# A change to a kernel

A Trainium2 kernel in raw Bass. Each change is traced through the code before it is run; then its result is given, and at the end why.

## The inputs

From the reference program:

~~~python
D_MODEL = 2048
BATCH = 1
SEQ = 256
DEPTH = 1
N_ATTN_HEADS = 8
HEAD_DIM = 128
D_ATTN = N_ATTN_HEADS * HEAD_DIM
D_CONV = D_MODEL - D_ATTN
D_MIX = D_ATTN + D_CONV
D_IN = 3 * D_ATTN + 2 * D_CONV
DILATED_BRANCHES = ((128, 1), (512, 4), (2048, 16))
BLK = 128
CONV_WIDTH = 31
D_FF = ((-(-8 * D_MODEL // 3) + 255) // 256) * 256
D_PLE = 256
EPS = 1e-6
kernel_name = "hymba_dilated_attn_conformer_conv_hybrid"
_drawn_inputs = setup_inputs
def setup_inputs(seed: int = 0) -> dict:
    key = jax.random.key(seed)
    ks = jax.random.split(key, 20)
    def nrm(k, shape, scale):
        return jax.random.normal(k, shape, jnp.float32) * scale
    def gain(k, n):
        return 1.0 + 0.02 * jax.random.normal(k, (DEPTH, n), jnp.float32)
    return {
        "x": nrm(ks[0], (BATCH, SEQ, D_MODEL), 1.0),
        "p": nrm(ks[1], (DEPTH, BATCH, SEQ, D_PLE), 1.0),
        "g_mix": gain(ks[2], D_MODEL),
        "w_in": nrm(ks[3], (DEPTH, D_MODEL, D_IN), D_MODEL ** -0.5),
        "w_dw": nrm(ks[4], (DEPTH, CONV_WIDTH, 1, D_CONV), CONV_WIDTH ** -0.5),
        "b_dw": nrm(ks[5], (DEPTH, D_CONV), 0.02),
        "g_conv_ln": gain(ks[6], D_CONV),
        "b_conv_ln": nrm(ks[7], (DEPTH, D_CONV), 0.02),
        "w_out": nrm(ks[8], (DEPTH, D_MIX, D_MODEL), D_MIX ** -0.5),
        "g_ffn": gain(ks[9], D_MODEL),
        "w_gate": nrm(ks[10], (DEPTH, D_MODEL, D_FF), D_MODEL ** -0.5),
        "w_up": nrm(ks[11], (DEPTH, D_MODEL, D_FF), D_MODEL ** -0.5),
        "w_down": nrm(ks[12], (DEPTH, D_FF, D_MODEL), D_FF ** -0.5),
        "g_ple": gain(ks[13], D_MODEL),
        "w_pgate": nrm(ks[14], (DEPTH, D_MODEL, D_MODEL), D_MODEL ** -0.5),
        "b_pgate": nrm(ks[15], (DEPTH, D_MODEL), 0.02),
        "w_ple": nrm(ks[16], (DEPTH, D_PLE, D_MODEL), D_PLE ** -0.5),
        "g_final": 1.0 + 0.02 * jax.random.normal(ks[17], (D_MODEL,), jnp.float32),
    }
def setup_inputs(seed=0):
    import zlib
    import numpy as np
    out = dict(_drawn_inputs(seed))
    spreads = {}
    factors = {'g_mix': 5.547,
     'b_dw': 10.19,
     'g_conv_ln': 18.975,
     'b_conv_ln': 19.963,
     'g_ffn': 4.358,
     'g_ple': 64.0,
     'b_pgate': 64.0,
     'g_final': 8.0}
    for name, (base, spread) in spreads.items():
        noise = np.random.default_rng([zlib.crc32(name.encode()), seed]).standard_normal(out[name].shape)
        drawn = base * np.exp(spread * noise) if base else spread * noise
        out[name] = __import__('jax').numpy.asarray(drawn.astype(out[name].dtype))
    for name, factor in factors.items():
        out[name] = (out[name] * factor).astype(out[name].dtype)
    return out
~~~

## The kernel

This version passes the check below. Parts that the changes do not touch are left out, as marked.

~~~python
import math
import concourse.bass as bass
from concourse import mybir
from contextlib import ExitStack
F32 = mybir.dt.float32
F32R = mybir.dt.float32r
I32 = mybir.dt.int32
ALU = mybir.AluOpType
ACT = mybir.ActivationFunctionType
AX = mybir.AxisListType
P = 128
T = 256
# ... lines 13 to 19 left out
CC = D_CONV // P
TAPS = 31
PAD = TAPS - 1
D_FF = 5632
FP = D_FF // NP
D_PLE = 256
EPS = 1e-6
SCALE = float(DH) ** -0.5
NEG = -1e30
LN2, LN3 = math.log(2.0), math.log(3.0)
IN0 = 0
IN_PANELS = ["cv0", "cg0", "cv1", "cg1", "q0", "k0", "v0", "q1", "k1", "v1"]
IN_COLUMN = {"q": 0, "k": D_ATTN, "v": 2 * D_ATTN, "cv": 3 * D_ATTN, "cg": 3 * D_ATTN + D_CONV}
PAIRED = 16
VALUE_COLUMN, GATE_COLUMN = IN_COLUMN["cv"], IN_COLUMN["cg"]
X_TURN_AT = {1: 2, 2: 5, 3: 9}
X_SPLIT_AT = {1: 0, 2: 5, 3: 9}
SMALL_AT, RB_AT = 12, 15
WO_A = IN0 + 8 * len(IN_PANELS)
WO_B = WO_A + 8
WO_C = WO_B + 8
FFN0 = WO_C + 16
# ... lines 42 to 48 stand in the diff
PER_LOOP = DOWN_AT + 8
LOOP_SLOTS = 7
S_QUADS = [i for i in range(QUADS) if QUAD_KINDS[i] == "S"]
S_FIRST, S_LAST = S_QUADS[0], S_QUADS[-1]
PLE0 = LOOP0 + PER_LOOP * LOOPS
DOWN0 = PLE0 + 4
PG0 = DOWN0 + 8
END = PG0 + 32
WARM_UPS = (6, 1, 3)
RB1_AT = FFN0 + 5
NORMAL_AT = [RB1_AT + 1 + i // 2 for i in range(QUADS)]
A_AT = [max(RB1_AT + 2 + i, FFN0 + 2 * i + 3) for i in range(QUADS - 1)] + [LOOP0 - 1]
S_GROUPS = [S_QUADS[n:n + 2] for n in range(0, len(S_QUADS), 2)]
X_SUMS_AT = [NORMAL_AT[group[-1]] for group in S_GROUPS]
S_AT = [NORMAL_AT[group[-1]] + 1 for group in S_GROUPS]
RAW = 4
SLOTS = 4
AHEAD = SLOTS
LAST = END - 8
LAST_PIECES = [(0, slice(0, NP)), (1, slice(0, NP // 2)), (1, slice(NP // 2, NP))]
OUT_GAIN = [(0, slice(3 * NP, D)), (1, slice(7 * D // 8, D))]
OUT_VECTOR = [(0, slice(0, 2 * NP)), (1, slice(0, NP)), (1, slice(NP, 2 * NP))]
# ... lines 71 to 81 left out
CONV_STEPS = [(19, 48), (48, 66), (67, 84)]
# ... lines 83 to 86 left out
MEAN_AT, VAR_AT, SPREAD_AT = 85, 88, 89
# ... lines 88 to 90 left out
def lo_count(m, it=0):
    return sum(by_pool(i) == by_pool(m) for i in range(m + 1)) + PER_LOOP * it
def taps_done(g, m):
    first, end = CONV_STEPS[g]
    weights = [1 if any(a - 2 <= i <= a + 2 for a in SCORES_AT.values()) else 2 for i in range(first, end)]
    return (TAPS - 1) * len(CONV_CHUNKS[g]) * sum(weights[:m - first]) // sum(weights)
def in_loop(m):
    return LOOP0 <= m < PLE0
def loop_unit(m):
    j = (m - LOOP0) % PER_LOOP
    if j >= DOWN_AT:
        return "D", (j - DOWN_AT) // 2, j % 2
    i = max(q for q in range(QUADS) if QUAD_AT[q] <= j)
    return QUAD_KINDS[i], i, j - QUAD_AT[i]
def splits_at(m):
    ahead = {LAST - 4: (0, 1), LAST - 3: (2, 3), LAST - 2: (4, 5), LAST - 1: (6,), LAST: (7,)}
    if m >= LAST - AHEAD:
        return [LAST + i for i in ahead.get(m, ())]
    return [m + AHEAD]
def hybrid_decoder_layer(nc, x, p, g_mix, w_in, w_dw, b_dw, g_conv_ln, b_conv_ln, w_out, g_ffn,
# ... lines 111 to 118 left out
    with ExitStack() as ctx:
# ... lines 120 to 123 left out
        w_raw = sb("w_raw", [P, RAW, 4, NP])
# ... lines 125 to 186 left out
        p1_sum, p5_sum, u2_sum, u3_sum = (sums[:, i] for i in range(4))
        w_sum = part(7168, 8, NP)
        gate_p = part(0, TT, NP)
        pw = part(1024, TT, D)
        b_rows = part(5120, D)
        gf_rows = part(7168, D)
        def x_norm(i):
            return w_sum[:, i].rearrange("p (k t) -> p k t", k=2)
        def s_raw(g):
            first = 2 * (g % 2)
            return sums[:, first:first + len(S_GROUPS[g])].rearrange("p n (s t) -> p n s t", s=4)
        def s_parts(n, count=1):
            return tuple(o[:, 4 + 2 * n:4 + 2 * (n + count)].rearrange("p (n a) (b t) -> p n (a b) t", a=2, b=2)
                         for o in (oT_hi, oT_lo))
        def a_parts(i):
            if i == QUADS - 1:
                return a_last[:, 0:2], a_last[:, 2:4]
            return nT_hi[:, 2 * i:2 * i + 2], nT_lo[:, 2 * i:2 * i + 2]
        ps = [ctx.enter_context(nc.psum_tensor(f"ps{i}", [P, NP], F32)) for i in range(8)]
        LOW = [(ps[0], ps[1]), (ps[2], ps[3])]
        HIGH = [(ps[4], ps[5]), (ps[6], ps[7])]
# ... lines 208 to 214 stand in the diff
        def conv_sum(c):
            bank = ps[4] if c < 2 else ps[5]
            return bank[:, (c % 2) * T:(c % 2 + 1) * T]
        last_banks = [HIGH[1][0], HIGH[1][1], LOW[1][0]]
        def pair_of(q):
            if q == 2:
                return HIGH[1]
            return LOW[q % 2] if q < Q_DOWN else HIGH[q % 2]
        spare_hi = oT_hi[:, :, :].rearrange("p (s k a) t -> p s k (a t)", k=2, a=2)
        spare_lo = oT_lo[:, :, :].rearrange("p (s k a) t -> p s k (a t)", k=2, a=2)
        def slot_of(m):
            if LAST <= m < LAST + 4:
                return spare_hi[:, m - LAST], spare_lo[:, m - LAST]
            if in_loop(m):
                n = (m - LOOP0) % PER_LOOP % LOOP_SLOTS
                if n == 4:
                    return w_more[:, 0:2], w_more[:, 2:4]
                if n > 4:
                    return w_extra[:, n - 5, 0:2], w_extra[:, n - 5, 2:4]
                return w_hi[:, n], w_lo[:, n]
            return w_hi[:, m % SLOTS], w_lo[:, m % SLOTS]
        def source_of(m):
            if not in_loop(m):
                return w_raw[:, (m // 2) % RAW, 2 * (m % 2):2 * (m % 2) + 2]
            kind, i, unit = loop_unit(m)
            raw = w_raw[:, i % RAW]
# ... lines 241 to 247 left out
        def slot_back(m):
            j = (m - LOOP0) % PER_LOOP
            if j >= LOOP_SLOTS:
                return LOOP_SLOTS
            return PER_LOOP - max(k for k in range(PER_LOOP) if k % LOOP_SLOTS == j) + j
        def slot_free(engine, m, it=0):
# ... lines 254 to 257 left out
            elif LOOP0 + SLOTS <= m < LOOP0 + LOOP_SLOTS:
                engine.wait_ge(half_done, FFN0)
            elif in_loop(m) and m >= LOOP0 + LOOP_SLOTS:
                engine.wait_ge(half_done, m - slot_back(m) + 1 + PER_LOOP * it)
            elif PLE0 <= m < PLE0 + SLOTS:
                engine.wait_ge(half_done, m - PER_LOOP % LOOP_SLOTS + 1)
            elif m >= SLOTS:
                engine.wait_ge(half_done, m - SLOTS + 1)
        raw_ready = [sem(f"raw_ready{i}") for i in range(RAW)]
        quad_ready = [sem(f"quad_ready{i}") for i in range(RAW)]
        w_sum_ready = sem("w_sum_ready")
        x_joined, x_normal, s_step, s_hi_ready, s_ready = sem("x_joined"), sem("x_normal"), sem("s_step"), sem("s_hi_ready"), sem("s_ready")
        a_hi_ready, a_ready = sem("a_hi_ready"), sem("a_ready")
        product_copied, combined, h_seeded, h_back, rb2_ready = sem("product_copied"), sem("combined"), sem("h_seeded"), sem("h_back"), sem("rb2_ready")
        raw_first = [sem(f"raw_first{i}") for i in range(4)]
        raw_value = [sem(f"raw_value{i}") for i in range(RAW)]
        raw_gate = [sem(f"raw_gate{i}") for i in range(RAW)]
# ... lines 275 to 281 left out
        hi_ready, lo_ready, lo_ready_pool = sem("hi_ready"), sem("lo_ready"), sem("lo_ready_pool")
# ... lines 283 to 300 left out
        swish_ready, act_ready, actT_turned, actT_hi_ready, actT_ready = sem("swish_ready"), sem("act_ready"), sem("actT_turned"), sem("actT_hi_ready"), sem("actT_ready")
# ... lines 302 to 307 left out
        def _(sp):
            def slot_split(n, it=0):
                if n >= RAW:
                    last = 2 * (n - RAW) + 1
                    if by_pool(last):
                        sp.wait_ge(lo_ready, lo_count(last - 1))
                        sp.wait_ge(lo_ready_pool, lo_count(last))
                    else:
                        sp.wait_ge(lo_ready, lo_count(last, it))
            def load(n, src, it=0, dst=None):
                slot_split(n, it)
                sp.dma_start(w_raw[:, n % RAW] if dst is None else dst, src).then_inc(raw_ready[n % RAW], 16)
            def load_x(at, count, x_sem):
                sp.dma_start(h[:, :, at:at + count], x_rows[:, :, at:at + count]).then_inc(x_sem, 16)
            def load_value(n):
                slot_split(n)
                sp.dma_start(w_raw[:, n % RAW, 0:2], w_in_v[:, 2 * n:2 * n + 2, VALUE_COLUMN:VALUE_COLUMN + NP]).then_inc(raw_value[n % RAW], 16)
            def load_gate(n):
                sp.dma_start(w_raw[:, n % RAW, 2:4], w_in_v[:, 2 * n:2 * n + 2, GATE_COLUMN:GATE_COLUMN + NP]).then_inc(raw_gate[n % RAW], 16)
            load_x(0, NP // 2, x_first)
            for i, column in enumerate((VALUE_COLUMN, VALUE_COLUMN, GATE_COLUMN, GATE_COLUMN)):
                if i == 2:
                    load_x(NP // 2, NP // 2, x_loaded[0])
                sp.dma_start(w_raw[:, 0, i], w_in_v[:, i % 2, column:column + NP]).then_inc(raw_first[i], 16)
# ... lines 332 to 335 left out
                load_value(n)
                load_gate(n)
                if n in (2, 4):
                    load_x((n // 2 + 1) * NP, NP, x_loaded[n // 2 + 1])
            n = PAIRED // 2
            for panel in IN_PANELS[2:]:
                column = IN_COLUMN[panel[:-1]] + NP * int(panel[-1])
                for k in range(4):
                    if n == PAIRED // 2:
                        for at, v, rows in ((G_FFN, g_ffn, KC), (G_PLE, g_ple, KC), (B_DW, b_dw, CC),
                                            (G_LN, g_conv_ln, CC), (B_LN, b_conv_ln, CC)):
                            sp.dma_start(par_raw[at:at + rows, :], v[0].rearrange("(r c) -> r c", c=P)).then_inc(small_loaded, 16)
                        sp.dma_start(taps_raw[0:TAPS, :], w_dw[0, :, 0, :]).then_inc(small_loaded, 16)
                        sp.dma_start(p_raw[:, :, :], p_rows).then_inc(small_loaded, 16)
                    load(n, w_in_v[:, 4 * k:4 * k + 4, column:column + NP])
                    n += 1
            for blocks in ((0,), (1,), (2, 3)):
                for c in range(4):
                    for k in blocks:
                        load(n, w_out_v[:, 4 * k:4 * k + 4, c * NP:(c + 1) * NP])
                        n += 1
            def load_quad(i, cols):
                raw = w_raw[:, i % RAW]
                sp.dma_start(raw[:, 0:4:3], w_gate_v[:, 2 * i:2 * i + 2, cols]).then_inc(quad_ready[i % RAW], 16)
                sp.dma_start(raw[:, 1:3], w_up_v[:, 2 * i:2 * i + 2, cols]).then_inc(quad_ready[i % RAW], 16)
            def quad_split(i, it):
                sp.wait_ge(lo_ready, lo_count(LOOP0 + QUAD_AT[i] + 1, it))
            def down_split(c, it):
                sp.wait_ge(lo_ready, lo_count(LOOP0 + DOWN_AT + 2 * c + 1, it))
            def load_down(c, rows):
                sp.dma_start(w_raw[:, c], w_down_v[:, rows, c * NP:(c + 1) * NP]).then_inc(raw_ready[c], 16)
            for i in range(QUADS):
                slot_split(n)
                load_quad(i, slice(0, NP))
                n += 1
            for i in range(RAW):
                slot_split(n)
                load_quad(i, slice(NP, 2 * NP))
                n += 1
            def feed_forward(it, last):
                for i in range(RAW, QUADS):
                    quad_split(i - RAW, it)
                    load_quad(i, bass.ds(it * NP + NP, NP))
                for c in range(4):
                    quad_split(c + RAW, it)
                    load_down(c, bass.ds(it * 4, 4))
                if not last:
                    for i in range(RAW):
                        down_split(i, it)
                        load_quad(i, bass.ds(it * NP + 2 * NP, NP))
            feed_forward(0, False)
            with sp.Fori(1, LOOPS - 1) as it:
                feed_forward(it, False)
            feed_forward(LOOPS - 1, True)
            n = PLE0 // 2
            for c in range(2):
                down_split(n % RAW, LOOPS - 1)
                sp.dma_start(w_raw[:, n % RAW].rearrange("p (k f) n -> p k (f n)", f=2),
                             w_ple_v[:, :, 2 * c * NP:2 * (c + 1) * NP]).then_inc(raw_ready[n % RAW], 16)
                n += 1
            for c in range(4):
                if c < 2:
                    down_split(n % RAW, LOOPS - 1)
                else:
                    slot_split(n)
                sp.dma_start(w_raw[:, n % RAW], w_down_v[:, 4 * LOOPS:4 * LOOPS + 4, c * NP:(c + 1) * NP]).then_inc(raw_ready[n % RAW], 16)
                n += 1
            sp.wait_ge(half_done, PLE0)
            sp.dma_start(b_rows, b_pgate[0].partition_broadcast(P)).then_inc(rows_loaded, 16)
            sp.dma_start(gf_rows, g_final.partition_broadcast(P)).then_inc(rows_loaded, 16)
            for c in range(4):
                for k in range(4):
                    load(n, w_pgate_v[:, 4 * k:4 * k + 4, c * NP:(c + 1) * NP])
                    n += 1
            for t in range(TT):
                for i, (tile, cols) in enumerate(OUT_GAIN):
                    if tile == t:
                        sp.wait_ge(y_gain_ready, i + 1)
                        sp.dma_start(out_rows[:, t, cols], h[:, t, cols]).then_inc(gain_stored[i], 16)
                for i, (tile, cols) in enumerate(OUT_VECTOR):
                    if tile == t:
                        sp.wait_ge(y_vector_ready, i + 1)
                        sp.dma_start(out_rows[:, t, cols], h[:, t, cols]).then_inc(vector_stored[i], 16)
            for stored in gain_stored + vector_stored + scalar_stored:
                sp.wait_ge(stored, 16)
        @block.gpsimd
        def _(pool):
# ... lines 423 to 436 left out
            def split_lo(m):
# ... lines 438 to 440 left out
                nc.gpsimd.tensor_tensor(w_lo[:, m % SLOTS], w_raw[:, (m // 2) % RAW, rows],
# ... lines 442 to 472 left out
            for i in range(6, QUADS):
# ... lines 474 to 485 left out
        def _(sc):
            def split_hi(m, it=0):
                if m < PAIRED:
                    sc.wait_ge((raw_gate if m % 2 else raw_value)[(m // 2) % RAW], 16 * (m // 2 // RAW + 1) - (16 if m // 2 % RAW == 0 else 0))
                elif m < FFN0:
                    sc.wait_ge(raw_ready[(m // 2) % RAW], 16 * (m // 2 // RAW + 1 - PAIRED // 2 // RAW))
                elif m < LOOP0:
                    sc.wait_ge(quad_ready[(m // 2) % RAW], 32 * ((m - FFN0) // 2 // RAW + 1))
                elif m < PLE0:
                    e = (m - LOOP0) // PER_LOOP
                    kind, i, unit = loop_unit(m)
                    if kind == "D":
                        sc.wait_ge(raw_ready[i], 16 * ((FFN0 - PAIRED) // 2 // RAW + e + 1) + 16 * it)
                    elif kind == "P" or unit < 2:
                        sc.wait_ge(quad_ready[i % RAW], 32 * (2 + 2 * e + i // 4 + 1) + 64 * it)
                    else:
                        sums_before = 3 * (len(S_QUADS) * e + S_QUADS.index(i))
                        sc.wait_ge(w_sum_ready, sums_before + (1 if unit == 2 else 3) + 3 * len(S_QUADS) * it)
                else:
                    sc.wait_ge(raw_ready[(m // 2) % RAW], 16 * ((FFN0 - PAIRED) // 2 // RAW + LOOPS + (m - PLE0) // 2 // RAW + 1))
# ... lines 506 to 569 left out
            def step(m):
# ... lines 571 to 635 left out
                if m in (SPREAD_AT + 1, SPREAD_AT + 2):
                    first = 4 * (m - SPREAD_AT - 1)
                    for c in range(first, first + 4):
# ... lines 639 to 653 left out
            def swish_of(done):
                sc.wait_ge(half_done, done)
                for t in range(TT):
                    nc.scalar.activation(swish[:, t], LOW[0][t][:, :], ACT.Silu, scale=rstd[:, 1, t:t + 1]).then_inc(swish_ready, 1)
            def seed(c, it, first):
# ... lines 659 to 662 left out
                else:
                    sc.wait_ge(h_back, 2 * (c - 1) + 8 * it)
                if c < 2 and not first:
                    sc.wait_ge(h_back, 8 * it - 8 + 2 * (c + 1))
                for t in range(TT):
                    nc.scalar.activation(DOWN_BANKS[c][t][:, :], h[:, t, c * NP:(c + 1) * NP], ACT.Copy).then_inc(h_seeded, 1)
            def read_back(c, it):
                sc.wait_ge(half_done, LOOP0 + DOWN_AT + 2 * (c + 1) + PER_LOOP * it)
                for t in range(TT):
                    nc.scalar.activation(h[:, t, c * NP:(c + 1) * NP], DOWN_BANKS[c][t][:, :], ACT.Copy).then_inc(h_back, 1)
            def act_hi(banks, j):
                sc.wait_ge(actT_turned, j + 1)
                for i in range(2):
                    ins = nc.scalar.activation(oT_hi[:, 2 * i:2 * i + 2], banks[i][:, :].rearrange("p (k t) -> p k t", k=2), ACT.Copy)
                ins.then_inc(actT_hi_ready, 1)
            def a_hi(i):
                sc.wait_ge(x_normal, i + 1)
                if i < QUADS - 1:
                    sc.wait_ge(half_done, FFN0 + 2 * i + 2)
                nc.scalar.activation(a_parts(i)[0], x_norm(i), ACT.Copy).then_inc(a_hi_ready, 1)
            def s_hi(g):
                sc.wait_ge(s_step, 4 * g + 4)
                nc.scalar.activation(s_parts(2 * g, len(S_GROUPS[g]))[0], s_raw(g), ACT.Copy).then_inc(s_hi_ready, 1)
            def sigmoid_gate(c):
                for t in range(TT):
                    sc.wait_ge(gate_in, 2 * c + t + 1)
                    nc.scalar.activation(gate_p[:, t], gate_p[:, t], ACT.Sigmoid).then_inc(gate_p_ready, 1)
            for m in range(IN0, LOOP0):
                step(m)
# ... lines 692 to 698 stand in the diff
                    if m == S_AT[g]:
                        s_hi(g)
                split_hi(m + AHEAD)
            for m in range(LOOP0 + SLOTS, LOOP0 + LOOP_SLOTS):
# ... lines 703 to 708 stand in the diff
                        act_hi(ACT_BANKS, it)
                    if t == QUAD_AT[S_LAST + 1]:
                        sc.wait_ge(half_done, LOOP0 + t + PER_LOOP * it)
                        nc.scalar.activation(p1_sum, P1[:, :], ACT.Copy).then_inc(product_copied, 1)
                        nc.scalar.activation(p5_sum, P5[:, :], ACT.Copy).then_inc(product_copied, 1)
                        seed(0, it, first)
                    if t == DOWN_AT - 1:
                        seed(1, it, first)
                    if t in (DOWN_AT + 1, DOWN_AT + 3, DOWN_AT + 5):
                        done = (t - DOWN_AT) // 2
                        read_back(done, it)
                        if done < 2:
                            seed(done + 2, it, first)
                    if t == DOWN_AT:
                        sc.wait_ge(combined, 3 + 8 * it)
                        nc.scalar.activation(swish[:, 0], swish[:, 0], ACT.Silu).then_inc(swish_ready, 1)
                    if t == DOWN_AT + 2:
                        sc.wait_ge(combined, 5 + 8 * it)
                        nc.scalar.activation(swish[:, 1], swish[:, 1], ACT.Silu).then_inc(swish_ready, 1)
                    m = LOOP0 + t + LOOP_SLOTS
                    if not last or t + LOOP_SLOTS < PER_LOOP:
                        split_hi(m, it)
                    elif t + LOOP_SLOTS - PER_LOOP < SLOTS:
                        split_hi(PLE0 + t + LOOP_SLOTS - PER_LOOP)
                read_back(3, it)
            feed_forward(0, False, True)
            with sc.Fori(1, LOOPS - 1) as it:
                feed_forward(it, False)
            feed_forward(LOOPS - 1, True)
# ... lines 738 to 779 left out
        def _(ve):
            def split_lo(m, it=0):
                ve.wait_ge(hi_ready, m + 1 + PER_LOOP * it)
                slot_free(ve, m, it)
                hi, lo = tiles_of(m)
                nc.vector.tensor_tensor(lo, source_of(m), hi.bitcast(F32), ALU.subtract).then_inc(lo_ready, 1)
            def split_lo_first(m, k):
# ... lines 787 to 790 left out
                nc.vector.tensor_tensor(w_lo[:, m, k], w_raw[:, 0, 2 * m + k], w_hi[:, m, k].bitcast(F32),
                                        ALU.subtract).then_inc(lo_ready if k else lo_first, 1)
# ... lines 793 to 811 left out
            def add_panel(q, c, done, it=0):
                ve.wait_ge(half_done, done + PER_LOOP * it)
# ... lines 814 to 817 left out
            def conv_ops(m):
                for g, (first, end) in enumerate(CONV_STEPS):
                    if first <= m < end:
# ... lines 821 to 967 left out
            def first_swiglu():
                ve.wait_ge(half_done, LOOP0)
# ... lines 970 to 973 left out
            def act_lo(banks, j):
# ... lines 975 to 978 left out
                ins.then_inc(actT_ready, 1)
# ... lines 980 to 983 left out
            def a_lo(i):
                ve.wait_ge(a_hi_ready, i + 1)
                hi, lo = a_parts(i)
                nc.vector.tensor_tensor(lo, x_norm(i), hi.bitcast(F32), ALU.subtract).then_inc(a_ready, 1)
            def x_sums(g):
                first, end = S_GROUPS[g][0], S_GROUPS[g][-1] + 1
                x = w_sum[:, first:end].rearrange("p n (k t) -> p n k t", k=2)
# ... lines 991 to 1003 left out
            def weight_sums(at, e, i, it=0):
                n = len(S_QUADS) * e + S_QUADS.index(i)
                done = 3 * len(S_QUADS) * it
                raw = w_raw[:, i % RAW]
                if at == 0:
                    ve.wait_ge(quad_ready[i % RAW], 32 * (2 + 2 * e + i // 4 + 1) + 64 * it)
                    if n:
                        ve.wait_ge(lo_ready, lo_count(LOOP0 + PER_LOOP * ((n - 1) // len(S_QUADS)) + QUAD_AT[S_QUADS[(n - 1) % len(S_QUADS)]] + 3, it))
                    else:
                        ve.wait_ge(a_ready, 4)
                        ve.wait_ge(s_step, 4 * len([g for g in S_GROUPS if g[0] < 4]))
                    nc.vector.tensor_tensor(w_sum[:, 0:2], raw[:, 1:3], raw[:, 0:2], ALU.subtract).then_inc(w_sum_ready, 1)
                else:
                    ve.wait_ge(w_sum_ready, 3 * n + 1 + done)
                    nc.vector.tensor_tensor(w_sum[:, 2], raw[:, 2], w_sum[:, 0], ALU.subtract).then_inc(w_sum_ready, 1)
                    ve.wait_ge(w_sum_ready, 3 * n + 2 + done)
                    nc.vector.tensor_tensor(w_sum[:, 3], raw[:, 3], w_sum[:, 2], ALU.subtract).then_inc(w_sum_ready, 1)
            def combine(dst, a, b):
                nc.vector.tensor_tensor(dst, a, b, ALU.add).then_inc(combined, 1)
            for m in range(IN0, LOOP0):
                step(m)
                if m == RB1_AT:
                    ve.wait_ge(rb_spread, 2)
                    nc.vector.tensor_copy(rb[:, :], LOW[1][0][:, 0:T]).then_inc(rb2_ready, 1)
                for i in range(QUADS):
                    if m == NORMAL_AT[i]:
                        normalise(i)
                for g in range(len(S_GROUPS)):
                    if m == X_SUMS_AT[g]:
                        x_sums(g)
                if m == LOOP0 - 1:
# ... lines 1035 to 1041 stand in the diff
                    if m == S_AT[g]:
                        s_lo(g)
                if not by_pool(m + AHEAD) and m < LOOP0 - 1:
                    split_lo(m + AHEAD)
            for m in range(LOOP0 + SLOTS, LOOP0 + LOOP_SLOTS):
                if m == LOOP0 + SLOTS + 2:
                    act_lo(ACT_BANKS, 0)
# ... lines 1049 to 1054 stand in the diff
                        act_lo(ACT_BANKS, it)
                    if t == QUAD_AT[S_LAST + 1] + 1:
                        ve.wait_ge(product_copied, 2 + 2 * it)
                        combine(u2_sum, p1_sum, P6[:, :])
                        ve.wait_ge(combined, 1 + 8 * it)
                        combine(u3_sum, u2_sum, P7[:, :])
                    if t == DOWN_AT:
                        ve.wait_ge(half_done, LOOP0 + t + PER_LOOP * it)
                        combine(swish[:, 0], p1_sum, P2[:, :])
                        ve.wait_ge(combined, 3 + 8 * it)
                        combine(p1_sum, p5_sum, P3[:, :])
                        combine(swish[:, 1], u3_sum, P4[:, :])
                        combine(act[:, 1], u3_sum, SPARE[:, :])
                    if t == DOWN_AT + 1:
                        ve.wait_ge(combined, 6 + 8 * it)
                        combine(act[:, 0], u2_sum, p1_sum)
                        combine(act[:, 1], act[:, 1], p5_sum)
                    if t == DOWN_AT + 3:
                        ve.wait_ge(combined, 8 + 8 * it)
                        ve.wait_ge(swish_ready, 4 + 2 * it)
                        for tile in range(TT):
                            ins = nc.vector.tensor_tensor(act[:, tile], act[:, tile], swish[:, tile], ALU.mult)
# ... lines 1077 to 1086 stand in the diff
                    elif t + LOOP_SLOTS - PER_LOOP < SLOTS:
                        split_lo(PLE0 + t + LOOP_SLOTS - PER_LOOP)
            feed_forward(0, False, True)
            with ve.Fori(1, LOOPS - 1) as it:
                feed_forward(it, False)
            feed_forward(LOOPS - 1, True)
            def gate_logits(c, t, cols, bank):
                nc.vector.scalar_tensor_tensor(gate_p[:, t, cols], bank, rstd[:, 2, t:t + 1],
                                               b_rows[:, c * NP + cols.start:c * NP + cols.stop], ALU.mult, ALU.add).then_inc(gate_in, 1)
            def gate_input(c):
                if c:
                    ve.wait_ge(h_ready, c)
                else:
                    ve.wait_ge(rows_loaded, 32)
                    ve.wait_ge(rstd_ready, 4)
                for t in range(TT):
                    gate_logits(c, t, slice(0, NP), pair_of(Q_PG + c)[t][:, :])
            def gated_input(c):
                cols = slice(c * NP, (c + 1) * NP)
                for t in range(TT):
                    ve.wait_ge(gate_p_ready, 2 * c + t + 1)
                    nc.vector.tensor_tensor(gate_p[:, t], gate_p[:, t], pw[:, t, cols], ALU.mult).then_inc(gated, 1)
# ... lines 1109 to 1112 left out
            for m in range(PLE0, END):
                if m == PLE0 + 1:
                    act_lo(HIGH[0], LOOPS)
                for c in range(4):
                    if m == DOWN0 + 2 * (c + 1):
                        ve.wait_ge(h_back, 8 * (LOOPS - 1) + 2 * (c + 1))
# ... lines 1119 to 1174 left out
        def _(pe):
            def arrived(m, it=0):
                pe.wait_ge(lo_ready_pool if by_pool(m) else lo_ready, lo_count(m, it))
            def add_tokens_by_columns(m, banks, x_hi, x_lo, last, it):
                arrived(m, it)
                hi, lo = slot_of(m)
                for k in range(2):
                    for t in range(TT):
# ... lines 1183 to 1185 left out
                        ins = nc.tensor.matmul(banks[t][:, :], x_lo[:, k, rows], hi[:, k], start=False, stop=last and k == 1, skip_group_check=True)
                ins.then_inc(half_done, 1)
            def tokens_by_columns(m, banks, x_hi, x_lo, first, last, it=0):
                arrived(m, it)
                hi, lo = slot_of(m)
                for k in range(2):
                    for t in range(TT):
                        rows = slice(t * P, (t + 1) * P)
                        start, stop = first and k == 0, last and k == 1
# ... lines 1195 to 1198 left out
            def first_column(m, k):
# ... lines 1200 to 1208 left out
                pe.wait_ge(lo_ready if k else lo_first, m + 1)
# ... lines 1210 to 1212 left out
            def columns_by_tokens(m, banks, x_hi, x_lo, first, last):
                arrived(m)
                s = m % SLOTS
                for k in range(2):
                    for c in range(4):
                        dst = banks[c // 2][:, (c % 2) * T:(c % 2 + 1) * T]
                        cols = slice(c * P, (c + 1) * P)
                        start, stop = first and k == 0 and c % 2 == 0, last and k == 1
# ... lines 1221 to 1358 left out
                pe.wait_ge(act_ready, j + 1)
                turn(act, 0, banks).then_inc(actT_turned, 1)
            def gate_and_up(m):
                arrived(m)
                s = m % SLOTS
                i, k = divmod(m - FFN0, 2)
                for f in range(2):
                    for t in range(TT):
                        dst = (LOW[0], HIGH[1])[(f + k) % 2][t][:, :]
                        row, tok = 2 * i + k, slice(t * P, (t + 1) * P)
                        nc.tensor.matmul(dst, nT_hi[:, row, tok], w_hi[:, s, f], start=row == 0, stop=False)
                        nc.tensor.matmul(dst, nT_hi[:, row, tok], w_lo[:, s, f], start=False, stop=False)
                        ins = nc.tensor.matmul(dst, nT_lo[:, row, tok], w_hi[:, s, f], start=False, stop=row == KC - 1)
                ins.then_inc(half_done, 1)
            def block_product(bank, x, w, first, last):
                nc.tensor.matmul(bank[:, :], x[0], w[0], start=first, stop=False)
                nc.tensor.matmul(bank[:, :], x[0], w[1], start=False, stop=False)
                return nc.tensor.matmul(bank[:, :], x[1], w[0], start=False, stop=last)
            def x_block(i, t, k):
                a_hi, a_lo = a_parts(i)
                tok = slice(t * P, (t + 1) * P)
                return a_hi[:, k, tok], a_lo[:, k, tok]
# ... lines 1381 to 1387 stand in the diff
                first, last = i == S_FIRST, i == S_LAST
# ... lines 1389 to 1404 stand in the diff
                block_product(P4, x_block(i, 1, 1), unit_tile(at + 3, 1), False, False).then_inc(half_done, 1)
            def eight_products(i, it, first_pass):
                at = LOOP0 + QUAD_AT[i]
                pe.wait_ge(a_ready, i + 1)
                if i == 0 and first_pass:
                    pe.wait_ge(rb2_ready, 1)
                elif i == 0:
                    pe.wait_ge(combined, 8 * it - 2)
                for k in range(2):
                    arrived(at + k, it)
                    for f in range(2):
                        up = f != k
                        for t in range(TT):
                            bank = ((P2, P4), (P3, SPARE))[up][t]
                            first = k == 0 and i == 0
                            ins = block_product(bank, x_block(i, t, k), unit_tile(at + k, f), first, i == QUADS - 1 and k == 1)
                    ins.then_inc(half_done, 1)
            def warm_up(times):
                for _ in range(times):
                    nc.tensor.matmul(ps[7][:, 0:P], mean_w[:, :], mean_w[:, :], start=True, stop=True)
            pe.wait_ge(consts_ready, 1)
            warm_up(WARM_UPS[0])
# ... lines 1427 to 1433 left out
                        first_column(m, k)
                    continue
                q, k = (m // 8, m % 8) if m >= PAIRED else (m % 2, m // 2)
                if k == 0 and q >= 3:
                    pe.wait_ge(panel_read, 2 if q == 4 else q - 1)
                product = columns_by_tokens if IN_PANELS[q][0] in "qk" else tokens_by_columns
                rows = slice(2 * k, 2 * k + 2)
                product(m, pair_of(q), nT_hi[:, rows], nT_lo[:, rows], k == 0, k == 7)
            for q0, start, halves, k0 in ((Q_WO_A, WO_A, 2, 0), (Q_WO_B, WO_B, 2, 4), (Q_WO_C, WO_C, 4, HEADS)):
                for c in range(4):
                    for k in range(halves):
                        m = start + halves * c + k
                        before(m)
                        if k == 0:
                            pe.wait_ge(panel_read, q0 + c - 1)
                        rows = slice(k0 + 2 * k, k0 + 2 * k + 2)
                        tokens_by_columns(m, pair_of(q0 + c), oT_hi[:, rows], oT_lo[:, rows], k == 0, k == halves - 1)
            for m in range(FFN0, LOOP0):
                before(m)
                if m == FFN0:
                    pe.wait_ge(panel_read, Q_DOWN - 1)
                gate_and_up(m)
# ... lines 1456 to 1467 stand in the diff
                    for k in range(2):
                        rows = slice(2 * k, 2 * k + 2)
                        add_tokens_by_columns(LOOP0 + DOWN_AT + 2 * c + k, DOWN_BANKS[c], oT_hi[:, rows], oT_lo[:, rows], k == 1, it)
            feed_forward(0, True)
            with pe.Fori(1, LOOPS - 1) as it:
                feed_forward(it)
            feed_forward(LOOPS - 1)
            for c in range(2):
                if c == 0:
                    pe.wait_ge(combined, 8 * LOOPS - 2)
                    pe.wait_ge(h_back, 8 * LOOPS - 2)
                    turn_act(HIGH[0], LOOPS)
                else:
                    pe.wait_ge(h_back, 8 * LOOPS)
                for k in range(2):
                    m = PLE0 + 2 * c + k
                    arrived(m)
                    for f in range(2):
                        if c == 1 and k == 0 and f == 1:
                            pe.wait_ge(pw_ready, 1)
                        for t in range(TT):
# ... lines 1489 to 1494 left out
            pe.wait_ge(actT_ready, FP)
# ... lines 1496 to 1545 left out
~~~

## The check

Each version is built for the chip and then run in the instruction-level simulator with its race detector on. The run must end, and the outputs must be finite and agree with the reference within bounds. A version can fail by a data race, a semaphore race, a deadlock, NaN or inf, wrong values, a read of memory that it has not written, or a refusal by the build. The simulator fills memory that was never written with NaN and refuses most reads of bytes that still belong to an earlier tile. The race detector takes semaphore waits and drains, with what follows from them, as order. Queue order serves between TensorE's matmuls and transposes, except in the row-tile case below; on another engine it does not order a compute instruction's write after an earlier compute instruction's read, whatever the distance. It also counts as data races, when nothing orders them, two engines on one PSUM bank and 32-partition quadrant, reads included; two matmuls from different row tiles of one tiling mode into one bank and quadrant; and two Pool instructions in which different Q7 cores both read or both write the same 16 partitions, the cores being counted from each operand's start partition. A wait on an engine's compute instruction covers its earlier compute instructions. Most reads of SBUF or PSUM bytes last written under another tensor's name are refused, padding included.

## Change 1, to the kernel above

~~~diff
--- before.py
+++ after.py
@@ -42,7 +42,7 @@
 LOOP0 = FFN0 + 16
 LOOPS = FP - 1
 QUADS = KC // 2
-QUAD_KINDS = "PPSSSSSP"
+QUAD_KINDS = "PSSPSSSP"
 QUAD_UNITS = [4 if kind == "S" else 2 for kind in QUAD_KINDS]
 QUAD_AT = [sum(QUAD_UNITS[:i]) for i in range(QUADS + 1)]
 DOWN_AT = QUAD_AT[QUADS]
@@ -208,7 +208,7 @@
         PLE_BANKS = [LOW[1], LOW[0], HIGH[1], LOW[1]]
         P1, P5, P2, P3, P4, SPARE, P7, P6 = ps
         DOWN_BANKS = [(P1, P5), (P7, P6), (P1, P5), (P7, P6)]
-        ACT_BANKS = (P1, P5)
+        ACT_BANKS = (P7, P6)
         SCORES_BANK, LN_BANK = ps[4], ps[5]
         def values_bank(hd):
             return SCORES_BANK if hd in (5, 7) else ps[7]
@@ -692,7 +692,7 @@
                 if m == LOOP0 - 1:
                     sc.wait_ge(rstd_ready, 3)
                     swish_of(LOOP0)
-                for i in range(QUADS):
+                for i in range(QUADS - 2):
                     if m == A_AT[i]:
                         a_hi(i)
                 for g in range(len(S_GROUPS)):
@@ -703,6 +703,8 @@
                 if m == LOOP0 + SLOTS + 2:
                     act_hi(ACT_BANKS, 0)
                 split_hi(m)
+            for i in (QUADS - 2, QUADS - 1):
+                a_hi(i)
             def feed_forward(it, last, first=False):
                 for t in range(PER_LOOP):
                     if t == 2 and not first:
@@ -1035,7 +1037,7 @@
                     ve.wait_ge(panel_read, Q_DOWN)
                     first_swiglu()
                     split_lo(m + AHEAD)
-                for i in range(QUADS):
+                for i in range(QUADS - 2):
                     if m == A_AT[i]:
                         a_lo(i)
                 for g in range(len(S_GROUPS)):
@@ -1049,6 +1051,9 @@
                 if m in (LOOP0 + SLOTS, LOOP0 + SLOTS + 1):
                     weight_sums(m - LOOP0 - SLOTS, 0, S_FIRST)
                 split_lo(m)
+            weight_sums(0, 0, S_QUADS[1])
+            for i in (QUADS - 2, QUADS - 1):
+                a_lo(i)
             def feed_forward(it, last, first=False):
                 for t in range(PER_LOOP):
                     if t == 2 and not first:
@@ -1077,10 +1082,11 @@
                         ins.then_inc(act_ready, 1)
                     for i in S_QUADS:
                         ahead = QUAD_AT[i] - LOOP_SLOTS
-                        if ahead >= 0 and t in (ahead, ahead + 1):
-                            weight_sums(t - ahead, 0, i, it)
-                        if ahead < 0 and not last and t - PER_LOOP in (ahead, ahead + 1):
-                            weight_sums(t - PER_LOOP - ahead, 1, i, it)
+                        for half in range(2):
+                            if t == ahead + half:
+                                weight_sums(half, 0, i, it)
+                            if t - PER_LOOP == ahead + half and not last:
+                                weight_sums(half, 1, i, it)
                     m = LOOP0 + t + LOOP_SLOTS
                     if not last or t + LOOP_SLOTS < PER_LOOP:
                         split_lo(m, it)
@@ -1381,7 +1387,7 @@
             def unit_tile(m, f):
                 hi, lo = slot_of(m)
                 return hi[:, f], lo[:, f]
-            def seven_products(i, it, first_pass):
+            def seven_products(i, it):
                 at = LOOP0 + QUAD_AT[i]
                 s_hi, s_lo = s_parts(S_QUADS.index(i))
                 s1, s2, s3, s4 = ((s_hi[:, 0, k], s_lo[:, 0, k]) for k in range(4))
@@ -1389,16 +1395,14 @@
                 pe.wait_ge(a_ready, i + 1)
                 pe.wait_ge(s_ready, S_QUADS.index(i) // 2 + 1)
                 arrived(at, it)
-                if first:
-                    pe.wait_ge(actT_ready, it + 1)
                 block_product(P1, x_block(i, 0, 0), unit_tile(at, 0), first, last)
                 block_product(P2, x_block(i, 0, 1), unit_tile(at, 1), False, False).then_inc(half_done, 1)
                 arrived(at + 1, it)
                 block_product(P3, s4, unit_tile(at + 1, 0), False, False).then_inc(half_done, 1)
                 arrived(at + 2, it)
                 block_product(P5, s1, unit_tile(at + 2, 0), first, last)
-                if first and not first_pass:
-                    pe.wait_ge(h_back, 8 * it)
+                if first:
+                    pe.wait_ge(actT_ready, it + 1)
                 block_product(P7, s3, unit_tile(at + 2, 1), first, last).then_inc(half_done, 1)
                 arrived(at + 3, it)
                 block_product(P6, s2, unit_tile(at + 3, 0), first, last)
@@ -1456,12 +1460,12 @@
             def feed_forward(it, first_pass=False):
                 for i in range(QUADS):
                     if QUAD_KINDS[i] == "S":
-                        seven_products(i, it, first_pass)
+                        seven_products(i, it)
                     else:
                         eight_products(i, it, first_pass)
                     if i == 0:
                         if not first_pass:
-                            pe.wait_ge(h_back, 8 * it - 2)
+                            pe.wait_ge(h_back, 8 * it)
                         turn_act(ACT_BANKS, it)
                 for c in range(4):
                     pe.wait_ge(h_seeded, 2 * (c + 1) + 8 * it)
~~~

### Trace

1. Hunks in order.
 - `QUAD_KINDS` "PPSSSSSP" → "PSSPSSSP": alters S_QUADS, QUAD_AT and S_GROUPS, and all unit offsets.
 - `ACT_BANKS` (P1, P5) → (P7, P6): ps[6] and ps[7] take the transposes of act.
 - Scalar: the a_hi loop stops at QUADS - 2, and a_hi(6), a_hi(7) follow the tiles LOOP0+4..6.
 - Vector: the same for a_lo, and weight_sums(0, 0, S_QUADS[1]) is added before a_lo(6).
 - Vector loop: weight_sums is scheduled per half, so a pair may straddle two passes.
 - PE: seven_products loses `first_pass`; the actT_ready wait moves from before P1 to before P7; the `h_back, 8 * it` wait leaves it, and the wait before turn_act rises from 8 * it - 2 to 8 * it.

2. Numbers. Units are 2,4,4,2,4,4,4,2, so QUAD_AT = [0,2,6,10,12,16,20,24,26], DOWN_AT = 26 and PER_LOOP = 34, both as before (two P-to-S swaps cancel). S_QUADS = [1,2,4,5,6], S_FIRST = 1, S_LAST = 6, S_GROUPS = [[1,2],[4,5],[6]]. The sizes of the groups are unchanged, and each is contiguous, which `w_sum[:, first:end]` requires. X_SUMS_AT = FFN0+7, 8, 9 and S_AT = FFN0+8, 9, 10, as before.

3. Banks. Does the transpose into P7, P6 overwrite live data in the first pass? gate_and_up filled LOW[0] and HIGH[1]; HIGH[1] is P6/P7. turn_act waits `act_ready, j + 1`, which follows the SwiGLU that consumes both pairs. In later passes P7/P6 were DOWN_BANKS[3], emptied by read_back(3), whose increments reach 8 * it, and that is exactly the new wait. The products into P1/P5 come after turn_act on PE, so the h_back wait covers read_back(2) too.

4. Is P7 overwritten by a product before act is read? `if first: pe.wait_ge(actT_ready, it + 1)` stands before the P7 product, and P6 comes after that. act_lo increments actT_ready; its first lines are left out. P1 and P5 no longer hold transposes, so their earlier start needs no such wait.

5. Accumulation starts. eight_products(0) starts P2, P3, P4 and SPARE; seven_products starts P1, P5, P7 and P6 at i = 1 and stops them at i = 6. `if t == QUAD_AT[S_LAST + 1]` is t = 24, after quad 6 as before. Quad 3 as P adds with `first` false. These agree.

6. Moved a_hi and a_lo. x_norm(6) and x_norm(7) are w_sum[:, 6] and w_sum[:, 7]; weight sums write only indices 0 to 3, so the sources survive. a_hi(6) waits half_done FFN0+14, an earlier tile, so no cycle. Scalar first splits LOOP0+4..6: tiles 4 and 5 need w_sum_ready 1 and 3, given by Vector at m = LOOP0+4 and LOOP0+5. Of Scalar, Vector's preceding split there needs only hi tiles already ahead in Scalar's order. PE needs a_ready 2 for quad 1, available earlier. No deadlock appears.

7. The first overwrite of w_sum 0..3. weight_sums with n = 0 waits a_ready 4 and s_step 4 × (groups with g[0] < 4 = 1) = 4, so quads 0..3 have been split into a and group [1,2] has been summed. Closed.

8. Vector schedule of the pairs. Quad 1: ahead = -5, so the next pass's halves run at t = 29, 30. Quad 2: ahead = -1, half 0 at t = 33 (or before pass 0) and half 1 at t = 0. Quads 4, 5, 6: t = 5, 6; 9, 10; 13, 14. In pass 0, half 0 of quad 2 has n = 1 and waits the lo split of LOOP0+2+3 = LOOP0+5, already issued. It also wants quad_ready[2] ≥ 32*3 = 96: two FFN loads plus the first loop load make 96. For e = 1 it wants 160 + 64*it, the next pass's load. On the last pass `not last` drops e = 1 and keeps half 1 of quad 2 at t = 0. The order of w_sum_ready increments stays 1, 2, 3 for each quad.

9. Who frees the raw buffer that weight_sums reads? SP uses `sp.wait_ge(lo_ready, lo_count(LOOP0 + QUAD_AT[i] + 1, it))` in quad_split, then load_quad(i + 4) refills w_raw[:, i % RAW]. This is safe only if both halves of quad i's weight sums stand on Vector before the lo split of unit 1, tile QUAD_AT[i]+1.
 - Steady passes: tile QUAD_AT[i]+1 is split at t = ahead + 1, after half 1 in the same trip. Quad 2 in pass 0: tile 7 splits at t = 0, after half 1. Quad 1 for pass 1: tile 3 splits at t = 30, after half 1. All ordered.
 - Quad 1 in pass 0: QUAD_AT[1]+1 = 3, so SP waits for LOOP0+3. That tile is split at m = LOOP0-1 by `split_lo(m + AHEAD)`, with AHEAD = 4. The weight sums come afterwards: `if m in (LOOP0 + SLOTS, LOOP0 + SLOTS + 1): weight_sums(m - LOOP0 - SLOTS, 0, S_FIRST)`, at m = LOOP0+4 and LOOP0+5.
 With the old kinds S_FIRST was 2 and QUAD_AT[2]+1 = 5, split at m = LOOP0+5 after half 1; that order is now lost.

10. Does another wait hold the refill back? In feed_forward(0, False) SP does quad_split(0) (tile 1), load_quad(4), quad_split(1) (tile 3), load_quad(5, ...) into w_raw[:, 1]. Nothing on w_sum_ready or any later lo_ready value precedes load_quad(5). In the other direction, weight_sums(.., 0, 1) waits quad_ready[1] ≥ 32*3 = 96, which is the earlier load of quad 1, not the refill.
 So the DMA's writes to raw[:, 0:4:3] and raw[:, 1:3] are unordered against Vector's reads of raw[:, 0:3] (half 0) and raw[:, 2], raw[:, 3] (half 1). The Trainium skill's page on DMA engines states that a DMA engine does not wait on semaphores itself; any wait is on the issuing sequencer, so only SP's waits count. This is an SBUF data race between SP's DMA and Vector.

11. Remaining place: seed and read_back banks are unchanged; seed's waits are partly in left-out lines 659-662 and are not judged.

12. Weighing. Banks, accumulation starts and w_sum reuse close on printed waits, and no wait cycle appears. The refill of w_raw[:, 1] by quad 5 in pass 0 is ordered after tile LOOP0+3 only, ahead of the quad 1 weight sums on Vector. The missing order holds on every schedule, so a detector that takes only semaphore order should report it; wrong values would be at most a later consequence. The forecast is a data race on w_raw.

Verdict before the run: it fails with a data race (chance of passing: 5 in 100).

### Result

The version failed with a data race.

~~~text
RaceCondition: Single-core race (core 0)
WRITE(w_raw) without proper synchronization with prior op READ(w_raw) which is DVE instruction #525, but this WRITE is only synchronized with DVE instructions through #524. The current op is SDMA packets on HWDGE queue of SP (qSPDynamicHW) engines 0,1,2,3,4,5,6,7,8,9,10,11,12,13,14,15 (#104 on engine 0).
Prior Instruction I-3192 : DVE TensorTensor wait:S[s_step]>=4 out=[dt.float32@arena_set+7168:[[11504, 128], [1, 1024]]] in=[dt.float32@w_raw_set+2560:[[8192, 128], [1, 1024]], dt.float32@w_raw_set+2048:[[8192, 128], [1, 1024]]] op=AluOpType.subtract  update:S[w_sum_ready]++1
Current Instruction I-258 :  SP DMACopy wait:S[lo_ready]>=96 out=[dt.float32@w_raw_set+2048:[[8192, 128], [1536, 2], [1, 512]]] in=[dt.float32@in_w_gate_set+7209472:[[5632, 128], [720896, 2], [1, 512]]] queue=qSPDynamicHW mode=Copy oob_is_err=True cce_op=AluOpType.bypass single_packet=False ant_dge_precooked=True  update:S[quad_ready1]+=16
~~~

## Trying a fix

Step 9 found it. I-258, SP's quad 5 refill of w_raw+2048, waits lo_ready>=96, covering DVE through #524; I-3192, half 0 for quad 1, is #525. The refill must also follow half 1, hence w_sum_ready at 3. Other printed quads are ordered already.

~~~diff
--- before.py
+++ after.py
@@ -361,4 +361,6 @@
             def quad_split(i, it):
                 sp.wait_ge(lo_ready, lo_count(LOOP0 + QUAD_AT[i] + 1, it))
+                if i == S_FIRST:
+                    sp.wait_ge(w_sum_ready, 3 + 3 * len(S_QUADS) * it)
             def down_split(c, it):
                 sp.wait_ge(lo_ready, lo_count(LOOP0 + DOWN_AT + 2 * c + 1, it))
~~~

The third increment of w_sum_ready follows the last raw read for quad 1, so both halves precede the refill. Those sums need only earlier loads, so no cycle forms; later passes reach 3 + 15 * it before their refill. Scalar already waits for 3 before tile LOOP0+5, whose lo split precedes increment 4; the semaphore stays ordered, since only Vector's subtractions raise it, one after another. The remaining risk is a fault hidden behind the first, likely in left-out lines about banks or slots. Chance of passing: 87 in 100.

The patched version passed the check.

The pass confirms that the refill lacked an order after the sums of quad 1, which the wait on `w_sum_ready` supplies; the patched version was not run on a chip. It cures the fault and keeps the whole change. In the first pass SP's refill of that buffer, with the loads behind it, now stands after both halves. In later passes the wait is redundant, since `lo_ready` already gives that order.

## Why change 1 failed

The deciding rule comes from the check: only semaphore waits and drains, with what follows from them, order SP's DMA after Vector's reads. Before the change the loader's wait on `lo_ready` reached a tile split after both halves of the first S quad's sums. The Trainium skill's overview calls unsynced access by independent engines a real hazard, so a chip could read refilled weights; no chip was run.

The trace in hindsight. The forecast was right; steps 9 and 10 decided it. Two phrases are false. Step 1 says that the new kinds alter "all unit offsets"; only QUAD_AT[2] (4 to 6) and QUAD_AT[3] (8 to 10) move. Step 2 says "two P-to-S swaps cancel"; one kind goes P to S (quad 1) and one goes S to P (quad 3), and the totals 26 and 34 stand. Step 3's "the SwiGLU that consumes both pairs" rests on left-out lines of `first_swiglu`, and step 4 left act_lo's first lines open. The patch touches neither the moved banks nor the moved waits, and the patched version passed the check, which settles those doubts for the checker.

To carry over. When a change moves the readers of a buffer in a schedule, check again that the loader's wait before the refill covers every one of them, separately for the first pass, where preloaded tiles may be split before the other readers of that buffer.
